# A change to a kernel

A Trainium2 kernel in Tile. Each change is traced through the code before it is run; then its result is given, and at the end why.

## The inputs

From the reference program:

~~~python
D_MODEL = 1024
BATCH = 1
SEQ = 256
DEPTH = 1
SSM_GROUP = 16
N_SSM_GROUPS = 32
SSM_WIDTH = SSM_GROUP * N_SSM_GROUPS
SSM_STATE = 64
DT_MIN = 0.001
DT_MAX = 0.1
N_HEADS = 8
HEAD_DIM = 64
ATTN_WIDTH = N_HEADS * HEAD_DIM
MOBA_BLOCK = 256
MOBA_TOPK = 3
Q_CHUNK = 128
ROPE_THETA = 10000.0
D_FF = 2816
RMS_EPS = 1e-6
NEG_INF = -1e30
IN_WIDTH = SSM_WIDTH + 3 * ATTN_WIDTH + 2 * D_MODEL
kernel_name = "hybrid_s5_moba_macaron_block"
_drawn_inputs = setup_inputs
def setup_inputs(seed: int = 0) -> dict:
    key = jax.random.key(seed)
    ks = iter(jax.random.split(key, 40))
    def nrm(shape, scale):
        return jax.random.normal(next(ks), shape, jnp.float32) * scale
    def gain(shape):
        return 1.0 + nrm(shape, 0.01)
    G, P, Hg = N_SSM_GROUPS, SSM_STATE, SSM_GROUP
    a_im_base = jnp.pi * jnp.arange(P, dtype=jnp.float32)
    return {
        "x": nrm((BATCH, SEQ, D_MODEL), 1.0),
        "ffn1_norm": gain((DEPTH, D_MODEL)),
        "ffn1_w_gate": nrm((DEPTH, D_MODEL, D_FF), D_MODEL ** -0.5),
        "ffn1_w_up": nrm((DEPTH, D_MODEL, D_FF), D_MODEL ** -0.5),
        "ffn1_w_down": nrm((DEPTH, D_FF, D_MODEL), D_FF ** -0.5),
        "mix_norm": gain((DEPTH, D_MODEL)),
        "w_in": nrm((DEPTH, D_MODEL, IN_WIDTH), D_MODEL ** -0.5),
        "ssm_a_re": -0.5 + nrm((DEPTH, G, P), 0.01),
        "ssm_a_im": a_im_base + nrm((DEPTH, G, P), 0.01),
        "ssm_b_re": nrm((DEPTH, G, P, Hg), (2.0 * Hg) ** -0.5),
        "ssm_b_im": nrm((DEPTH, G, P, Hg), (2.0 * Hg) ** -0.5),
        "ssm_c_re": nrm((DEPTH, G, Hg, P), (2.0 * P) ** -0.5),
        "ssm_c_im": nrm((DEPTH, G, Hg, P), (2.0 * P) ** -0.5),
        "ssm_d": nrm((DEPTH, SSM_WIDTH), 1.0),
        "ssm_log_dt": jax.random.uniform(next(ks), (DEPTH, G), jnp.float32, math.log(DT_MIN), math.log(DT_MAX)),
        "glu_w": nrm((DEPTH, SSM_WIDTH, SSM_WIDTH), SSM_WIDTH ** -0.5),
        "glu_b": nrm((DEPTH, SSM_WIDTH), 0.01),
        "w_branch_ssm": nrm((DEPTH, SSM_WIDTH, D_MODEL), SSM_WIDTH ** -0.5),
        "w_branch_attn": nrm((DEPTH, ATTN_WIDTH, D_MODEL), ATTN_WIDTH ** -0.5),
        "w_out": nrm((DEPTH, D_MODEL, D_MODEL), D_MODEL ** -0.5),
        "ffn2_norm": gain((DEPTH, D_MODEL)),
        "ffn2_w_gate": nrm((DEPTH, D_MODEL, D_FF), D_MODEL ** -0.5),
        "ffn2_w_up": nrm((DEPTH, D_MODEL, D_FF), D_MODEL ** -0.5),
        "ffn2_w_down": nrm((DEPTH, D_FF, D_MODEL), D_FF ** -0.5),
        "final_norm": gain((D_MODEL,)),
    }
def setup_inputs(seed=0):
    import zlib
    import numpy as np
    out = dict(_drawn_inputs(seed))
    spreads = {}
    factors = {'ffn1_norm': 8.0,
     'mix_norm': 8.0,
     'ssm_a_re': 64.0,
     'ssm_a_im': 41.36,
     'ssm_b_re': 60.816,
     'ssm_b_im': 59.384,
     'ssm_c_re': 59.76,
     'ssm_c_im': 59.6,
     'ssm_log_dt': 43.208,
     'glu_b': 200.0,
     'ffn2_norm': 199.436,
     'final_norm': 184.773}
    for name, (base, spread) in spreads.items():
        noise = np.random.default_rng([zlib.crc32(name.encode()), seed]).standard_normal(out[name].shape)
        drawn = base * np.exp(spread * noise) if base else spread * noise
        out[name] = __import__('jax').numpy.asarray(drawn.astype(out[name].dtype))
    for name, factor in factors.items():
        out[name] = (out[name] * factor).astype(out[name].dtype)
    return out
~~~

## The kernel

This version passes the check below.

~~~python
import math
from contextlib import ExitStack
import numpy as np
import concourse.bass as bass
import concourse.tile as tile
from concourse import mybir
from concourse._compat import with_exitstack
F32 = mybir.dt.float32
F32R = mybir.dt.float32r
I32 = mybir.dt.int32
AF = mybir.ActivationFunctionType
ALU = mybir.AluOpType
AX = mybir.AxisListType
PSUM = bass.MemoryType.PSUM
T = 256
D = 1024
KD = D // 128
FF = 2816
KF = FF // 128
SW = 512
NH = 8
HD = 64
NGP = 16
NC = 64
UT = 8
RB = 5
FH1, FH2 = 2, 1
RMS_EPS = 1e-6
NEG = -1e30
MAGIC = 12582912.0
TWO_PI = 2.0 * math.pi
C1 = 6.28125
C2 = math.floor((TWO_PI - C1) * 2.0 ** 18) / 2.0 ** 18
C3 = TWO_PI - C1 - C2
PI_LO = 3.1415925
TURN = 6.283185
EXP_C = [1.9875691500e-4, 1.3981999507e-3, 8.3334519073e-3, 4.1665795894e-2, 1.6666665459e-1, 5.0000001201e-1, 1.0]
RSQRT_MAGIC = float(0x5F1FFFF9)
RSQRT_A = 0.703952253
RSQRT_B = 2.38924456
_COLS = {}
_off = 0
for _n, _w in (("ident", 128), ("mask", 128), ("cos", T), ("sin", T), ("chunk", NC), ("eye32", 32),
               ("glub", 4), ("d", 4), ("are", NGP), ("aim", NGP), ("ldt", NGP)):
    _COLS[_n] = (_off, _off + _w)
    _off += _w
CONST_W = _off
@with_exitstack
def hybrid_layer(ctx: ExitStack, tc: tile.TileContext, xT, wst, consts, bc, out):
    nc = tc.nc
    V, S, G, PE = nc.vector, nc.scalar, nc.gpsimd, nc.tensor
    NU = wst.shape[0]
    cp = ctx.enter_context(tc.tile_pool(name="cp", bufs=1))
    ring = ctx.enter_context(tc.tile_pool(name="ring", bufs=RB))
    stg = ctx.enter_context(tc.tile_pool(name="stg", bufs=4))
    ev = ctx.enter_context(tc.tile_pool(name="ev", bufs=2))
    ps_m = ctx.enter_context(tc.tile_pool(name="ps_m", bufs=3, space=PSUM))
    ps_s = ctx.enter_context(tc.tile_pool(name="ps_s", bufs=2, space=PSUM))
    ps_a = ctx.enter_context(tc.tile_pool(name="ps_a", bufs=3, space=PSUM))
    ctx.enter_context(tc.manual_schedule())
    def tt(out, a, b, op=ALU.mult, eng=None):
        (eng or V).tensor_tensor(out=out, in0=a, in1=b, op=op)
    def ts(out, a, s1, op0, s2=None, op1=None, eng=None):
        if op1 is None:
            (eng or V).tensor_scalar(out=out, in0=a, scalar1=s1, scalar2=None, op0=op0)
        else:
            (eng or V).tensor_scalar(out=out, in0=a, scalar1=s1, scalar2=s2, op0=op0, op1=op1)
    def stt(out, a, s, b, op0, op1):
        V.scalar_tensor_tensor(out=out, in0=a, scalar=s, in1=b, op0=op0, op1=op1)
    def act(out, a, func=AF.Copy, **kw):
        S.activation(out=out, in_=a, func=func, **kw)
    xg = cp.tile([128, 4 * KD + KD * T], F32, name="xg")
    gn = xg[:, 0:4 * KD].rearrange("p (a k) -> p a k", a=4)
    x = xg[:, 4 * KD:].rearrange("p (k t) -> p k t", k=KD)
    cst = cp.tile([128, CONST_W], F32, name="cst")
    def const(n):
        return cst[:, _COLS[n][0]:_COLS[n][1]]
    ident = const("ident")
    ones = cp.tile([128, 128], F32, name="ones")
    V.memset(ones, 1.0)
    warm = cp.tile([128, 1], F32, name="warm")
    act(warm, ones[:, 0:1], AF.Silu)
    halfpi = cp.tile([128, 1], F32, name="halfpi")
    V.memset(halfpi, math.pi / 2)
    inv = cp.tile([128, T], F32, name="inv")
    inv_tm = cp.tile([128, 2], F32, name="inv_tm")
    nrm = cp.tile([128, 2, 2], F32, name="nrm")
    acc = cp.tile([128, T], F32, name="acc")
    staged, split = {}, {}
    state = {"load": 0, "hi": 0, "lo": 0, "back": 0, "at": -1}
    LA = RB - 1
    def cuts(n):
        return [0, 256, 512, 1024] if n == 0 else [0, 512, 1024] if n == 1 else [0, 1024]
    def load(n, i):
        if i == 0:
            staged[n] = stg.tile([128, UT * 128], F32, name="stage", tag="stage")
        c = slice(*cuts(n)[i:i + 2])
        nc.sync.dma_start(out=staged[n][:, c], in_=wst[n, :, c])
    def hi(n, i):
        if i == 0:
            split[n] = [ring.tile([128, UT * 128], F32R, name="wh", tag="wh"), None]
            split.pop(n - RB, None)
        c = slice(*cuts(n)[i:i + 2])
        act(split[n][0][:, c], staged[n][:, c])
    def lo(n, i):
        if i == 0:
            split[n][1] = ring.tile([128, UT * 128], F32R, name="wl", tag="wl")
        c = slice(*cuts(n)[i:i + 2])
        tt(split[n][1][:, c], staged[n][:, c], split[n][0][:, c], ALU.subtract)
    def load_to(u):
        while state["load"] <= min(u, NU - 1):
            load(state["load"], 0)
            state["load"] += 1
    def split_hi(u):
        while state["hi"] <= min(u, NU - 1):
            load_to(state["hi"])
            hi(state["hi"], 0)
            state["hi"] += 1
    def split_lo(u):
        while state["lo"] <= min(u, NU - 1):
            split_hi(state["lo"])
            lo(state["lo"], 0)
            staged.pop(state["lo"])
            state["lo"] += 1
    deferred = []
    hooks = {}
    def weight(n, cnt=1):
        u, s = divmod(n, UT)
        if u > state["at"]:
            state["at"] = u
            split_hi(u + LA - state["back"])
            split_lo(u + LA - 1 - state["back"])
            load_to(u + LA + 2)
            while deferred:
                deferred.pop(0)()
            if u in hooks:
                hooks.pop(u)()
        h, lo = split[u]
        return h[:, s * 128:(s + cnt) * 128], lo[:, s * 128:(s + cnt) * 128]
    pos = [0]
    def mm3(ps, n, xh, xl, start, stop):
        wh, wl = weight(n)
        PE.matmul(ps, wh, xh, start=start, stop=False)
        PE.matmul(ps, wh, xl, start=False, stop=False)
        PE.matmul(ps, wl, xh, start=False, stop=stop)
    def gemm(xh, xl, nk, ps=None):
        if ps is None:
            ps = ps_m.tile([128, T], F32, name="mm", tag="mm")
        for k in range(nk):
            mm3(ps, pos[0] + k, xh[:, k, :], xl[:, k, :], k == 0, k == nk - 1)
        pos[0] += nk
        return ps
    xh = cp.tile([128, KD, T], F32R, name="xh")
    xl = cp.tile([128, KD, T], F32R, name="xl")
    def split_x(k, g):
        act(xh[:, k, :], x[:, k, :], scale=gn[:, g, k:k + 1])
        stt(xl[:, k, :], x[:, k, :], gn[:, g, k:k + 1], xh[:, k, :], ALU.mult, ALU.subtract)
    def square(k, first, last=False):
        dst = acc if first else ev.tile([128, T], F32, name="sq", tag="sq")
        act(dst, x[:, k, :], AF.Square)
        if not first:
            tt(acc, acc, dst, ALU.add, eng=V if last else G)
    def norm(extra=None):
        pss = [ps_a.tile([128, 1], F32, name="nps", tag="at") for _ in range(2)]
        terms = [acc] if extra is None else [acc, extra]
        for n, a in enumerate(terms):
            for i in range(2):
                for o in (0, 64):
                    PE.matmul(pss[i][o:o + 64, :], a[:, i * 128 + o:i * 128 + o + 64], ones[:, 0:1],
                              start=n == 0, stop=n == len(terms) - 1)
        v, t, y = nrm[:, 0, :], nrm[:, 1, :], inv_tm
        for i in range(2):
            ts(v[:, i:i + 1], pss[i], 1.0 / D, ALU.mult, RMS_EPS, ALU.add)
        ts(y.bitcast(I32), v.bitcast(I32), -0.5, ALU.mult, RSQRT_MAGIC, ALU.add)
        tt(t, y, y)
        tt(t, t, v)
        stt(y, t, RSQRT_B, y, ALU.subtract, ALU.mult)
        tt(t, y, y)
        stt(t, t, RSQRT_A * RSQRT_A, v, ALU.mult, ALU.mult)
        ts(v, t, -0.375 * RSQRT_A, ALU.mult, 1.25 * RSQRT_A, ALU.add)
        tt(v, v, t)
        stt(y, v, 1.875 * RSQRT_A, y, ALU.subtract, ALU.mult)
    def spread(copy=True):
        dg = ev.tile([128, 2, 128], F32, name="dg", tag="sq")
        ps = ps_a.tile([128, T], F32, name="ips", tag="at")
        for i in range(2):
            ts(dg[:, i, :], ident, inv_tm[:, i:i + 1], ALU.mult)
        PE.matmul(ps, ones, dg.rearrange("p a b -> p (a b)"), start=True, stop=True)
        act(inv, ps)
        return ps
    def psum(i):
        if i % 2:
            return ps_a.tile([128, T], F32, name="mma", tag="at")
        return ps_m.tile([128, T], F32, name="mm", tag="mm")
    def ffn(pool, bg, parts, norm_at, done):
        kh = KF // parts
        for f in range(parts):
            ah = pool.tile([128, kh, T], F32R, name="ah", tag="ah")
            al = pool.tile([128, kh, T], F32R, name="al", tag="al")
            def finish(j, gs, up):
                tt(gs, gs, up)
                act(ah[:, j, :], gs)
                deferred.append(lambda o=al[:, j, :], a=gs, b=ah[:, j, :]: tt(o, a, b, ALU.subtract))
            def gated(gp):
                gs = ev.tile([128, T], F32, name="gs", tag="gs")
                tt(gs, gp, inv)
                act(gs, gs, AF.Silu)
                return gs
            for j in range(kh):
                if f == 0 and j < 2:
                    if j == 0:
                        first = [psum(i) for i in range(4)]
                        for k in range(KD):
                            for i in range(4):
                                mm3(first[i], pos[0], xh[:, k, :], xl[:, k, :], k == 0, k == KD - 1)
                                pos[0] += 1
                            if k == norm_at:
                                norm()
                        if norm_at is None:
                            norm()
                        spread()
                    gs = gated(first[2 * j])
                    finish(j, gs, first[2 * j + 1])
                else:
                    gs = gated(gemm(xh, xl, KD, psum(0)))
                    finish(j, gs, gemm(xh, xl, KD, psum(1)))
                bg(1.5)
            for m in range(KD):
                ps = gemm(ah, al, kh)
                t = ev.tile([128, T], F32, name="dn", tag="sg")
                stt(t, ps, 0.5, inv, ALU.mult, ALU.mult)
                tt(x[:, m, :], t, x[:, m, :], ALU.add)
                if f == parts - 1:
                    done(m)
                bg(0.8)
    def s5_build(pool, tab):
        bct = pool.tile([128, 4, NGP, 32], F32, name="bct")
        def fetch():
            nc.sync.dma_start(out=cst, in_=consts)
            nc.sync.dma_start(out=bct, in_=bc.rearrange("p (a g n) -> p a g n", a=4, g=NGP))
        hooks[2] = fetch
        br, bi, cr, ci = (bct[:, i] for i in range(4))
        sm = pool.tile([128, 48, NGP], F32, name="sm")
        ki = pool.tile([128, NGP], I32, name="ki")
        names = {}
        def s(n):
            if n not in names:
                names[n] = len(names)
            return sm[:, names[n], :]
        def pts(out, a, s1, op0, s2=None, op1=None):
            ts(out, a, s1, op0, s2, op1, eng=G)
        def ptt(out, a, b, op=ALU.mult):
            tt(out, a, b, op, eng=G)
        def pstt(out, a, s1, b, op0, op1):
            pts(s("tmp"), a, s1, op0)
            ptt(out, s("tmp"), b, op1)
        def exp(dst, src):
            a, b, r, p = s("ea"), s("eb"), s("er"), s("ep")
            pts(a, src, 88.0, ALU.min, -87.0, ALU.max)
            pts(b, a, 1.0 / math.log(2.0), ALU.mult, MAGIC, ALU.add)
            pts(b, b, MAGIC, ALU.subtract)
            pstt(r, b, -0.693359375, a, ALU.mult, ALU.add)
            pstt(r, b, 2.12194440e-4, r, ALU.mult, ALU.add)
            pts(p, r, EXP_C[0], ALU.mult)
            for c in EXP_C[1:]:
                pstt(p, p, c, r, ALU.add, ALU.mult)
            pts(p, p, 1.0, ALU.add)
            pts(ki, b, 127.0, ALU.add, 8388608.0, ALU.mult)
            ptt(dst, p, ki.bitcast(F32))
        def reduce(dst, src, t):
            pts(t, src, 1.0 / TWO_PI, ALU.mult, MAGIC, ALU.add)
            pts(t, t, MAGIC, ALU.subtract)
            pstt(dst, t, -C1, src, ALU.mult, ALU.add)
            pstt(dst, t, -C2, dst, ALU.mult, ALU.add)
            pstt(dst, t, -C3, dst, ALU.mult, ALU.add)
        yield 0.0
        are, aim = const("are"), const("aim")
        dt, y, t = s("dt"), s("y"), s("t")
        exp(dt, const("ldt"))
        ptt(t, aim, dt)
        reduce(y, t, s("k"))
        phi = s("phi")
        pts(t, y, 4.0, ALU.mult)
        reduce(phi, t, s("k"))
        pts(y, y, PI_LO, ALU.min, -PI_LO, ALU.max)
        u, uh, ul = s("u"), s("uh"), s("ul")
        pts(u, phi, 1.0 / TWO_PI, ALU.mult)
        pts(uh, u, 48.0, ALU.add)
        pts(uh, uh, 48.0, ALU.subtract)
        ptt(ul, u, uh, ALU.subtract)
        yk = s("yk")
        ptt(t, are, dt)
        mag = s("mag")
        exp(mag, t)
        den = s("den")
        ptt(den, are, are)
        ptt(t, aim, aim)
        ptt(den, den, t, ALU.add)
        sn, cs = s("sn"), s("cs")
        yield 8.0
        act(yk, y, AF.Abs)
        act(sn, y, AF.Sin)
        act(cs, yk, AF.Sin, scale=-1.0, bias=halfpi)
        m2, m4 = s("m2"), s("m4")
        ptt(m2, mag, mag)
        ptt(m4, m2, m2)
        pr, pi = {}, {}
        for d in range(1, 5):
            pr[d], pi[d] = s(f"pr{d}"), s(f"pi{d}")
        ptt(pr[1], mag, cs)
        ptt(pi[1], mag, sn)
        def cmul(o, a, b):
            ptt(s("q1"), pr[a], pr[b])
            ptt(s("q2"), pi[a], pi[b])
            ptt(s("q3"), pr[a], pi[b])
            ptt(s("q4"), pi[a], pr[b])
            ptt(pr[o], s("q1"), s("q2"), ALU.subtract)
            ptt(pi[o], s("q3"), s("q4"), ALU.add)
        nr, fr, fi = s("nr"), s("fr"), s("fi")
        V.reciprocal(out=den, in_=den)
        pts(nr, pr[1], -1.0, ALU.add)
        ptt(s("q1"), nr, are)
        ptt(s("q2"), pi[1], aim)
        ptt(s("q3"), pi[1], are)
        ptt(s("q4"), nr, aim)
        ptt(s("q1"), s("q1"), s("q2"), ALU.add)
        ptt(s("q3"), s("q3"), s("q4"), ALU.subtract)
        ptt(fr, s("q1"), den)
        ptt(fi, s("q3"), den)
        cmul(2, 1, 1)
        cmul(3, 2, 1)
        cmul(4, 2, 2)
        npr, npi = {}, {}
        for d in range(1, 5):
            npr[d], npi[d] = s(f"npr{d}"), s(f"npi{d}")
            pts(npr[d], pr[d], -1.0, ALU.mult)
            pts(npi[d], pi[d], -1.0, ALU.mult)
        shape = [128, NGP, NC]
        t1 = pool.tile(shape, F32, name="t1", tag="t1")
        t2 = pool.tile(shape, F32, name="t2", tag="t2")
        ch = const("chunk")[:, None, :].to_broadcast(shape)
        C = tab.tile(shape, F32, name="rotc", tag="rotc")
        Sn = tab.tile(shape, F32, name="rots", tag="rots")
        tt(C, uh[:, :, None].to_broadcast(shape), ch)
        yield 1.2
        tt(Sn, ul[:, :, None].to_broadcast(shape), ch)
        yield 1.2
        tt(t1, C, Sn, ALU.add)
        yield 1.2
        ts(t1, t1, MAGIC, ALU.add, MAGIC, ALU.subtract)
        yield 0.7
        tt(t1, C, t1, ALU.subtract)
        yield 1.2
        tt(t1, t1, Sn, ALU.add)
        yield 1.2
        act(t2, t1, AF.Abs)
        act(Sn, t1, AF.Sin, scale=TURN)
        act(C, t2, AF.Sin, scale=-TURN, bias=halfpi)
        M4 = tab.tile(shape, F32, name="m4t", tag="m4t")
        G.tensor_copy(M4, m4[:, :, None].to_broadcast(shape))
        G.memset(M4[:, :, 0:1], 0.0)
        yield 0.1
        w = [128, NGP, 32]
        q1 = pool.tile(w, F32, name="q1", tag="t1")
        q2 = pool.tile(w, F32, name="q2", tag="t2")
        def bcast(a):
            return a[:, :, None].to_broadcast(w)
        def cpair(dst, ar, ai, br_, bi_, op):
            n = ar.shape[1]
            a1, a2 = q1[:, :n], q2[:, :n]
            tt(a1, ar, br_)
            tt(a2, ai, bi_)
            tt(dst, a1, a2, op)
        bbr = pool.tile(w, F32, name="bbr")
        bbi = pool.tile(w, F32, name="bbi")
        cpair(bbr, br, bi, bcast(fr), bcast(fi), ALU.subtract)
        yield 1.9
        cpair(bbi, bi, br, bcast(fr), bcast(fi), ALU.add)
        yield 1.9
        Rt = [tab.tile([128, NGP, 128], F32, name=f"rt{i}", tag=f"rt{i}") for i in range(2)]
        Rp = pool.tile([128, 8, 4, 32], F32, name="rp")
        CA = [tab.tile([128, NGP, 5, 32], F32, name=f"ca{i}") for i in range(2)]
        Tt = tab.tile([128, NGP, 4, 32], F32, name="tt")
        G.memset(Tt, 0.0)
        def fill_r(part, half):
            sl = slice(8 * half, 8 * half + 8)
            w8 = [128, 8, 32]
            def b8(a):
                return a[:, sl, None].to_broadcast(w8)
            for e in range(4):
                o = Rp[:, :, 3 - e, :]
                if e == 0:
                    act(o, (bbr, bbi)[part][:, sl])
                elif part == 0:
                    cpair(o, bbr[:, sl], bbi[:, sl], b8(pr[e]), b8(pi[e]), ALU.subtract)
                else:
                    cpair(o, bbr[:, sl], bbi[:, sl], b8(pi[e]), b8(pr[e]), ALU.add)
                yield 1.0 if e else 0.1
        def turn_r(part, half):
            for b in range(2):
                ps = ps_s.tile([128, 4, 128], F32, name="rps", tag="s5")
                for i in range(4):
                    PE.transpose(ps[:, i, :], Rp[:, 4 * b + i].rearrange("p a b -> p (a b)"), ident)
                g0 = 8 * half + 4 * b
                act(Rt[part][:, g0:g0 + 4, :], ps)
                yield 0.3
        g1 = pool.tile(w, F32, name="g1")
        g2 = pool.tile(w, F32, name="g2")
        def fill_c(part):
            for e in range(5):
                o = CA[part][:, :, e, :]
                if e == 0:
                    ts(o, (cr, ci)[part], 1.0 if part == 0 else -1.0, ALU.mult, eng=G)
                    continue
                ptt(g1, cr, bcast((pr, npi)[part][e]))
                ptt(g2, ci, bcast((pi, npr)[part][e]))
                ptt(o, g1, g2, (ALU.subtract, ALU.add)[part])
        fill_c(0)
        fill_c(1)
        for part in range(2):
            for half in range(2):
                yield from fill_r(part, half)
                yield 2.0
                yield from turn_r(part, half)
        kps = ps_s.tile([128, 4, 128], F32, name="kps", tag="s5")
        for j in range(4):
            for part in range(2):
                for q in range(4):
                    PE.matmul(kps[32 * q:32 * q + 32, j, :], (bbr, bbi)[part][:, 4 * j + q, :],
                              CA[part][:, 4 * j + q, 0:4, :].rearrange("p a b -> p (a b)"),
                              start=part == 0, stop=part == 1)
        yield 1.9
        ed = pool.tile([128, 4, 32], F32, name="ed")
        tt(ed, const("eye32")[:, None, :].to_broadcast([128, 4, 32]),
           const("d")[:, :, None].to_broadcast([128, 4, 32]))
        tt(kps[:, :, 0:32], kps[:, :, 0:32], ed, ALU.add)
        yield 1.9
        Tv = Tt.rearrange("p (j q) t n -> p j q (t n)", q=4)
        for q in range(4):
            for sh in range(4):
                act(Tv[32 * sh:32 * sh + 32, :, q, 32 * sh:128], kps[32 * q:32 * q + 32, :, 0:128 - 32 * sh])
            yield 0.5
        tab_out.update(C=C, S=Sn, M4=M4, Rt=Rt, CA=CA, T=Tt)
    tab_out = {}
    def mixer(pool, tab):
        C, Sn, M4, Rt, CA, Tt = (tab_out[n] for n in ("C", "S", "M4", "Rt", "CA", "T"))
        def token_major(name, side):
            acc2 = [ps_m.tile([128, 512], F32, name=name, tag="mm") for _ in range(2)]
            for k in range(KD):
                wh, wl = weight(pos[0], 4)
                for i in range(2):
                    sl = slice(i * 128, (i + 1) * 128)
                    PE.matmul(acc2[i], xh[:, k, sl], wh, start=k == 0, stop=False)
                    PE.matmul(acc2[i], xh[:, k, sl], wl, start=False, stop=False)
                    PE.matmul(acc2[i], xl[:, k, sl], wh, start=False, stop=k == KD - 1)
                pos[0] += 4
                if k in side:
                    side[k]()
            return acc2
        up = token_major("up", {2: norm})
        spread()
        cosi, sini = const("cos"), const("sin")
        U = pool.tile([128, NGP, 2, 32], F32, name="U")
        for i in range(2):
            us = pool.tile([128, 512], F32, name="us5", tag="us5", bufs=2)
            act(us, up[i], scale=inv_tm[:, i:i + 1])
            V.transpose(out=U[:, :, i, :], in_=us.rearrange("p (g n) -> p g n", g=NGP))
        Uc = U.rearrange("p g i c -> p g (i c)")
        tt(cosi, cosi, inv)
        tt(sini, sini, inv)
        Wr = pool.tile([128, NGP, NC], F32, name="Wr", tag="Wr")
        Wi = pool.tile([128, NGP, NC], F32, name="Wi", tag="Wi")
        W2r, W2i = Wr, Wi
        X = tab.tile([128, 2, NGP, NC], F32, name="X", tag="rt0")
        Xr, Xi = X[:, 0], X[:, 1]
        G.memset(Xr[:, :, 0:1], 0.0)
        G.memset(Xi[:, :, 0:1], 0.0)
        def enter_state(h):
            sl = slice(8 * h, 8 * h + 8)
            bp = [ps_s.tile([128, 8, NC], F32, name="bps", tag="s5") for _ in range(2)]
            for g2 in range(2):
                o = slice(64 * g2, 64 * g2 + 64)
                for gp in range(8):
                    for part in range(2):
                        PE.matmul(bp[part][o, gp, :], Rt[part][:, 8 * h + gp, o], Uc[:, 8 * h + gp, :],
                                  start=True, stop=True)
            t1 = pool.tile([128, 8, NC], F32, name="z1", tag="z1", bufs=2)
            t2 = pool.tile([128, 8, NC], F32, name="z2", tag="z2", bufs=2)
            tt(t1, bp[0], C[:, sl])
            tt(t2, bp[1], Sn[:, sl])
            tt(Wr[:, sl], t1, t2, ALU.add)
            t1 = pool.tile([128, 8, NC], F32, name="z1", tag="z1", bufs=2)
            t2 = pool.tile([128, 8, NC], F32, name="z2", tag="z2", bufs=2)
            tt(t1, bp[1], C[:, sl])
            tt(t2, bp[0], Sn[:, sl])
            tt(Wi[:, sl], t1, t2, ALU.subtract)
        def flat(a):
            return a.rearrange("p g c -> p (g c)")
        def scan(h):
            sl = slice(8 * h, 8 * h + 8)
            for a, b in ((Wr, W2r), (Wi, W2i)):
                V.tensor_tensor_scan(out=flat(b[:, sl]), data0=flat(M4[:, sl]), data1=flat(a[:, sl]), initial=0.0,
                                     op0=ALU.mult, op1=ALU.add)
        def leave_state(h):
            sl = slice(8 * h, 8 * h + 8)
            n = NC - 1
            for dst, a, b, op, eng in ((Xr, W2r, W2i, ALU.subtract, V), (Xi, W2i, W2r, ALU.add, G)):
                t1 = pool.tile([128, 8, NC], F32, name="z1", tag="z1", bufs=2)
                t2 = pool.tile([128, 8, NC], F32, name="z2", tag="z2", bufs=2)
                tt(t1[:, :, 0:n], a[:, sl, 0:n], C[:, sl, 0:n], eng=eng)
                tt(t2[:, :, 0:n], b[:, sl, 0:n], Sn[:, sl, 0:n], eng=eng)
                tt(dst[:, sl, 1:NC], t1[:, :, 0:n], t2[:, :, 0:n], op, eng=eng)
        yt = {}
        def s5_out(j):
            yp = ps_s.tile([128, 4, 4, 32], F32, name="yps", tag="s5")
            ypf = yp.rearrange("p g t n -> p g (t n)")
            for gg in range(4):
                for term in range(3):
                    for par in range(2):
                        gp = 2 * (4 * j + gg) + par
                        if term == 0:
                            l, r = Xr[:, gp, :], CA[0][:, gp, 1:5, :]
                        elif term == 1:
                            l, r = Xi[:, gp, :], CA[1][:, gp, 1:5, :]
                        else:
                            l, r = Uc[:, gp, :], Tt[:, gp]
                        PE.matmul(ypf[64 * par:64 * par + 64, gg, :], l, r.rearrange("p a b -> p (a b)"),
                                  start=term == 0, stop=term == 2)
            yg = pool.tile([128, 4, 4, 32], F32, name="yg", tag="us5", bufs=2)
            act(yg.rearrange("p t g n -> p g t n"), yp, AF.Gelu_apprx_tanh)
            return yg
        def s5_turn(j, yg):
            if j == 0:
                yhl = tab.tile([128, 2, 4, T], F32R, name="yhl", tag="rt1")
                yt["h"], yt["l"] = yhl[:, 0], yhl[:, 1]
                yt["f"] = pool.tile([128, 4, T], F32, name="yf", tag="qks")
            yp = ps_s.tile([128, 4, 2, 2, 32], F32, name="ytp", tag="s5")
            for t in range(4):
                PE.transpose(yp[:, t].rearrange("p a i c -> p (a i c)"), yg[:, t].rearrange("p g n -> p (g n)"), ident)
            sl = slice(2 * j, 2 * j + 2)
            for i in range(2):
                act(yt["f"][:, sl, i * 128:(i + 1) * 128].rearrange("p a (t c) -> p a t c", t=4),
                    yp[:, :, :, i, :].rearrange("p t a c -> p a t c"))
            act(yt["h"][:, sl, :], yt["f"][:, sl, :])
            tt(yt["l"][:, sl, :], yt["f"][:, sl, :], yt["h"][:, sl, :], ALU.subtract)
        raw = {}
        def qk(name):
            raw[name + "s"] = pool.tile([128, 4, T], F32, name=name + "s", tag="qks")
            if name == "q":
                raw["q"] = qz.rearrange("p (m e) t -> p m e t", e=2)[:, :, 0, :]
            else:
                raw["k"] = pool.tile([128, 4, T], F32, name="k", tag="k")
            for m in range(4):
                ps = gemm(xh, xl, KD)
                act(raw[name][:, m, :], ps)
                yield
            for b in range(4):
                o = b ^ 1
                S.dma_start(out=raw[name + "s"][32 * b:32 * b + 32], in_=raw[name][32 * o:32 * o + 32])
            yield
        qz = pool.tile([128, NH, T], F32, name="qz")
        G.memset(qz.rearrange("p (m e) t -> p m e t", e=2)[0:64, :, 1, :], 0.0)
        def rope_q(m):
            t1 = pool.tile([128, T], F32, name="r1", tag="z1", bufs=2)
            t2 = pool.tile([128, T], F32, name="r2", tag="z2", bufs=2)
            tt(t1, raw["q"][:, m, :], cosi)
            tt(t2, raw["qs"][:, m, :], sini, eng=G)
            for e in range(2):
                o = slice(64 * e, 64 * e + 64)
                tt(qz[o, 2 * m + e, :], t1[o], t2[o], ALU.add)
            G.memset(qz[64:128, 2 * m, :], 0.0)
        def rope_k(m):
            t1 = pool.tile([128, T], F32, name="r1", tag="z1", bufs=2)
            t2 = pool.tile([128, T], F32, name="r2", tag="z2", bufs=2)
            tt(t1, raw["k"][:, m, :], cosi)
            tt(t2, raw["ks"][:, m, :], sini, eng=G)
            tt(raw["k"][:, m, :], t1, t2, ALU.add)
        mask = const("mask")
        at = {}
        def scores(h):
            sp = ps_a.tile([128, 3, 128], F32, name="sps", tag="at")
            kt = raw["k"][:, h // 2, :]
            PE.matmul(sp[:, 0, :], qz[:, h, 0:128], kt[:, 0:128], start=True, stop=True)
            PE.matmul(sp[:, 1:3, :].rearrange("p a b -> p (a b)"), qz[:, h, 128:256], kt, start=True, stop=True)
            dg = sp[:, 0:3:2, :]
            tt(dg, dg, mask[:, None, :].to_broadcast([128, 2, 128]), ALU.add)
            mx = ev.tile([128, 2], F32, name="mx", tag="mx")
            V.tensor_reduce(out=mx[:, 0:1], in_=sp[:, 0, :], axis=AX.X, op=ALU.max)
            V.tensor_reduce(out=mx[:, 1:2], in_=sp[:, 1:3, :].rearrange("p a b -> p (a b)"), axis=AX.X, op=ALU.max)
            ts(mx, mx, -0.125, ALU.mult)
            pt = pool.tile([128, 3, 128], F32, name="pt", tag="pt", bufs=3)
            sm = ev.tile([128, 2], F32, name="sme", tag="sme")
            act(pt[:, 0, :], sp[:, 0, :], AF.Exp, scale=0.125, bias=mx[:, 0:1], accum_out=sm[:, 0:1])
            act(pt[:, 1:3, :].rearrange("p a b -> p (a b)"), sp[:, 1:3, :].rearrange("p a b -> p (a b)"), AF.Exp,
                scale=0.125, bias=mx[:, 1:2], accum_out=sm[:, 1:2])
            return pt, sm
        def normalise(pt, sm):
            V.reciprocal(out=sm, in_=sm)
            act(pt[:, 0, :], pt[:, 0, :], scale=sm[:, 0:1])
            act(pt[:, 1:3, :], pt[:, 1:3, :], scale=sm[:, 1:2])
        def turn_p(pt):
            pp = ps_a.tile([128, 3, 128], F32, name="ptp", tag="at")
            for b in range(3):
                PE.transpose(pp[:, b, :], pt[:, b, :], ident)
            pq = pool.tile([128, 3, 128], F32, name="pq", tag="pq", bufs=3)
            act(pq, pp)
            return pq
        def pv(m, pqs):
            op = ps_a.tile([128, T], F32, name="ops", tag="at")
            for e in range(2):
                h = 2 * m + e
                PE.matmul(op[64 * e:64 * e + 64, :], at["v"][:, 0, 64 * h:64 * h + 64],
                          pqs[e][:, 0:2, :].rearrange("p a b -> p (a b)"), start=True, stop=False)
            for e in range(2):
                h = 2 * m + e
                PE.matmul(op[64 * e:64 * e + 64, 128:256], at["v"][:, 1, 64 * h:64 * h + 64],
                          pqs[e][:, 2, :], start=False, stop=True)
            act(at["h"][:, m, :], op)
            tt(at["l"][:, m, :], op, at["h"][:, m, :], ALU.subtract)
        sgb = pool.tile([128, KD, T], F32, name="sgb")
        at["h"] = at["l"] = None
        pend, pqs, ygs = {}, {}, {}
        gq = qk("q")
        gk = qk("k")
        for m in range(3):
            next(gq)
        enter_state(0)
        next(gq)
        next(gq)
        enter_state(1)
        scan(0)
        for m in range(4):
            next(gk)
            rope_q(m)
            if m == 1:
                scan(1)
        next(gk)
        def score(h):
            pend[h] = scores(h)
        def turn(h):
            pqs[h] = turn_p(pend.pop(h)[0])
        def norm_p(h):
            normalise(*pend[h])
        def weigh(m):
            pv(m, [pqs.pop(2 * m), pqs.pop(2 * m + 1)])
        def s5(j):
            ygs[j] = s5_out(j)
        vp = token_major("vp", {1: lambda: rope_k(0), 2: lambda: rope_k(1), 3: lambda: rope_k(2), 4: lambda: rope_k(3),
                                6: lambda: score(0)})
        at["v"] = tab.tile([128, 2, 512], F32, name="vsb", tag="m4t")
        score(1)
        norm_p(0)
        for i in range(2):
            act(at["v"][:, i, :], vp[i], scale=inv_tm[:, i:i + 1])
        leave_state(0)
        leave_state(1)
        at["h"] = tab.tile([128, 4, T], F32R, name="oh", tag="rotc")
        at["l"] = tab.tile([128, 4, T], F32R, name="ol", tag="rots")
        side = {m: [] for m in range(8)}
        for m in range(8):
            if m in (3, 5, 7):
                side[m] += [(weigh, (m - 3) // 2)]
            side[m] += [(turn, m)]
            if m < 6:
                side[m] += [(score, m + 2)]
            if m < 7:
                side[m] += [(norm_p, m + 1)]
        side[4] += [(s5, 0)]
        side[5] += [(s5, 1)]
        side[6] += [(lambda h: s5_turn(h, ygs[h]), 0)]
        side[7] += [(lambda h: s5_turn(h, ygs[h]), 1)]
        for m in range(8):
            ps = gemm(xh, xl, KD)
            tt(sgb[:, m, :], ps, inv)
            for f, h in side[m]:
                f(h)
        zh = pool.tile([128, 4, T], F32R, name="zh", tag="Wr")
        zl = pool.tile([128, 4, T], F32R, name="zl", tag="Wi")
        for m in range(4):
            ps = gemm(yt["h"], yt["l"], 4)
            if m == 0:
                weigh(3)
            for q in (2 * m, 2 * m + 1):
                act(sgb[:, q, :], sgb[:, q, :], AF.Sigmoid)
            sg = ev.tile([128, T], F32, name="sg", tag="sg")
            act(sg, ps, AF.Sigmoid, bias=const("glub")[:, m:m + 1])
            tt(sg, sg, yt["f"][:, m, :])
            act(zh[:, m, :], sg)
            tt(zl[:, m, :], sg, zh[:, m, :], ALU.subtract)
        for m in range(8):
            ps = gemm(at["h"], at["l"], 4)
            tt(sgb[:, m, :], sgb[:, m, :], ps)
        gs = {}
        def gate(m):
            ps = gemm(xh, xl, KD)
            gs[m] = ev.tile([128, T], F32, name="gs", tag="gs")
            tt(gs[m], ps, inv)
            act(gs[m], gs[m], AF.Sigmoid)
        gate(0)
        for m in range(8):
            if m < 7:
                gate(m + 1)
            ps = gemm(zh, zl, 4)
            t = gs.pop(m)
            tt(t, t, ps)
            tt(sgb[:, m, :], t, sgb[:, m, :], ALU.add)
            for q in ([m] if m == 7 else range(7) if m == 6 else []):
                act(xh[:, q, :], sgb[:, q, :])
                tt(xl[:, q, :], sgb[:, q, :], xh[:, q, :], ALU.subtract)
    def load_x(k0, k1):
        c = slice(0 if k0 == 0 else 4 * KD + k0 * T, 4 * KD + k1 * T)
        nc.sync.dma_start(out=xg[:, c], in_=xT[:, c])
    load_x(0, 1)
    load(0, 0)
    load(0, 1)
    load_x(1, 2)
    load(0, 2)
    load_x(2, 4)
    load(1, 0)
    load(1, 1)
    load_x(4, 6)
    load(2, 0)
    load_x(6, 8)
    load(3, 0)
    for k, parts in ((0, ((0, 0), (0, 1))), (1, ((0, 2),)), (2, ((1, 0),)), (3, ((1, 1),)), (4, ()), (5, ((2, 0),)),
                     (6, ()), (7, ((3, 0),))):
        split_x(k, 0)
        for n, i in parts:
            hi(n, i)
            lo(n, i)
        if k >= 4:
            square(k - 4, k == 4, True)
    for k in range(4, KD):
        square(k, False, True)
    state.update(load=4, hi=4, lo=4)
    def idle(n):
        pass
    with tc.tile_pool(name="tab", bufs=1) as tab:
        with tc.tile_pool(name="f1", bufs=1) as f1:
            gen = s5_build(f1, tab)
            next(gen)
            def after_ffn1(m):
                split_x(m, 1)
                square(m, m == 0, m == KD - 1)
            owed = [0.0]
            def bg(budget):
                owed[0] += budget
                while owed[0] > 0:
                    owed[0] -= next(gen, 1e9)
            ffn(f1, bg, FH1, None, after_ffn1)
            for _ in gen:
                pass
        with tc.tile_pool(name="mx", bufs=1) as mxp:
            mixer(mxp, tab)
            for m in range(8):
                ps = gemm(xh, xl, KD)
                tt(x[:, m, :], ps, x[:, m, :], ALU.add)
                square(m, m == 0, m == KD - 1)
    with tc.tile_pool(name="f2", bufs=1) as f2:
        for k in range(KD):
            split_x(k, 2)
        last = ev.tile([128, T], F32, name="last", tag="us")
        def after_ffn2(m):
            if m < KD - 1:
                square(m, m == 0)
            else:
                tt(last, x[:, m, :], x[:, m, :])
            act(x[:, m, :], x[:, m, :], scale=gn[:, 3, m:m + 1])
        ffn(f2, idle, FH2, 4, after_ffn2)
        norm(last)
        ips = spread()
        for k in range(KD):
            tt(x[:, k, :], x[:, k, :], *((inv, ALU.mult, G) if k in (2, 5, 7) else (ips,)))
        for k in range(0, KD, 2):
            nc.sync.dma_start(out=out[:, k:k + 2, :], in_=x[:, k:k + 2, :])
def _perm():
    col = np.arange(T)
    i, r = np.divmod(col, 128)
    s, c = np.divmod(r, 32)
    return i * 128 + 4 * c + s
def _feature_perm():
    f = np.arange(SW)
    ft, r = np.divmod(f, 128)
    j, par = np.divmod(ft, 2)
    gg, n = np.divmod(r, 32)
    gp = 2 * (4 * j + gg) + par
    return gp * 32 + n
def _tiles(w):
    k, n = w.shape
    return w.reshape(k // 128, 128, n // 128, 128).transpose(0, 2, 1, 3)
def kernel(**inputs):
    import concourse.bacc as _bacc
    from concourse.bass_utils import run_bass_kernel_spmd as _run
    a = {n: np.asarray(v) for n, v in inputs.items()}
    perm, fp = _perm(), _feature_perm()
    def cols(w):
        t = _tiles(w)
        return t.transpose(1, 0, 2, 3).reshape(-1, 128, 128)
    def rows(w):
        return _tiles(w).reshape(-1, 128, 128)
    def swiglu_w(n, parts):
        kh = KF // parts
        g, u = _tiles(a[n + "_w_gate"][0]), _tiles(a[n + "_w_up"][0])
        gu = np.stack([g.transpose(1, 0, 2, 3), u.transpose(1, 0, 2, 3)], axis=1)
        dn = a[n + "_w_down"][0]
        seq = []
        for f in range(parts):
            part = gu[f * kh:(f + 1) * kh]
            if f == 0:
                seq.append(part[:2].transpose(2, 0, 1, 3, 4).reshape(-1, 128, 128))
                part = part[2:]
            seq += [part.reshape(-1, 128, 128), cols(dn[f * kh * 128:(f + 1) * kh * 128])]
        return seq
    wi = a["w_in"][0]
    o = np.cumsum([0, SW, NH * HD, NH * HD, NH * HD, D, D])
    wu, wq, wk, wv, wgs, wga = (wi[:, o[i]:o[i + 1]] for i in range(6))
    glu = a["glu_w"][0][fp][:, fp]
    gates = cols(wgs).reshape(KD, KD, 128, 128)
    branch = cols(a["w_branch_ssm"][0][fp]).reshape(KD, 4, 128, 128)
    mixed = [gates[0]]
    for m in range(KD):
        mixed += [gates[m + 1], branch[m]] if m < KD - 1 else [branch[m]]
    stream = swiglu_w("ffn1", FH1) + [
        rows(wu), cols(wq), cols(wk), rows(wv), cols(wga), cols(glu),
        cols(a["w_branch_attn"][0])] + mixed + [cols(a["w_out"][0])] + swiglu_w("ffn2", FH2)
    wst = np.concatenate(stream, axis=0)
    nu = wst.shape[0] // UT
    wst = np.ascontiguousarray(wst.reshape(nu, UT, 128, 128).transpose(0, 2, 1, 3)).reshape(nu, 128, UT * 128)
    xT = a["x"][0][perm].T.reshape(KD, 128, T).transpose(1, 0, 2).reshape(128, -1)
    gains = np.concatenate([a[n].reshape(KD, 128).T for n in ("ffn1_norm", "mix_norm", "ffn2_norm", "final_norm")], axis=1)
    pos = perm.astype(np.float32)
    freq = (np.float32(10000.0) ** (-np.arange(0, HD, 2, dtype=np.float32) / np.float32(HD))).astype(np.float32)
    ang = (pos[None, :] * freq[:, None]).astype(np.float32)
    cos, sin = np.cos(ang), np.sin(ang)
    p128 = perm[:128]
    mask = np.where(p128[None, :] <= p128[:, None], np.float32(0.0), np.float32(NEG))
    def pairs(w):
        return np.broadcast_to(w, (NGP * 2, 64)).reshape(NGP, 128).T
    parts = {
        "ident": np.eye(128), "mask": mask, "cos": np.tile(cos, (4, 1)),
        "sin": np.concatenate([-sin, sin, -sin, sin]), "chunk": np.broadcast_to(np.arange(NC), (128, NC)),
        "eye32": np.tile(np.eye(32), (4, 1)), "glub": a["glu_b"][0][fp].reshape(4, 128).T,
        "d": a["ssm_d"][0].reshape(4, 128).T, "are": pairs(a["ssm_a_re"][0]), "aim": pairs(a["ssm_a_im"][0]),
        "ldt": pairs(a["ssm_log_dt"][0][:, None]),
    }
    consts = np.concatenate([parts[n].astype(np.float32) for n in _COLS], axis=1)
    def padded(w):
        z = np.zeros((NGP, 2, 64, 2, 16), np.float32)
        w = w.reshape(NGP, 2, 64, 16)
        for g in range(2):
            z[:, g, :, g, :] = w[:, g]
        return z.reshape(NGP, 128, 32).transpose(1, 0, 2).reshape(128, -1)
    bc = np.concatenate([padded(a["ssm_b_re"][0]), padded(a["ssm_b_im"][0]),
                         padded(a["ssm_c_re"][0].transpose(0, 2, 1)), padded(a["ssm_c_im"][0].transpose(0, 2, 1))], axis=1)
    host = {"xT": np.concatenate([gains, xT], axis=1), "wst": wst, "consts": consts, "bc": bc}
    nc = _bacc.Bacc("TRN2", target_bir_lowering=False, num_devices=1)
    arrays, args = {}, []
    for n, v in host.items():
        v = np.ascontiguousarray(v, dtype=np.float32)
        arrays[f"in_{n}_dram"] = v
        args.append(nc.dram_tensor(f"in_{n}_dram", v.shape, F32, kind="ExternalInput").ap())
    args.append(nc.dram_tensor("out_0_dram", (128, KD, T), F32, kind="ExternalOutput").ap())
    with tile.TileContext(nc) as tc:
        hybrid_layer(tc, *args)
    r = _run(nc, [arrays], core_ids=[0])
    got = r.results[0]["out_0_dram"]
    y = np.empty((T, D), np.float32)
    y[perm] = got.transpose(2, 1, 0).reshape(T, D)
    return y.reshape(1, T, D)
~~~

## The check

Each version is built for the chip and then run in the instruction-level simulator with its race detector on. The run must end, and the outputs must be finite and agree with the reference within bounds. A version can fail by a data race, a semaphore race, a deadlock, NaN or inf, wrong values, a read of memory that it has not written, or a refusal by the build. The simulator fills memory that was never written with NaN and refuses most reads of bytes that still belong to an earlier tile. Tile gives a tile its slot at its first write; tiles of one tag take their slots in the order in which the code first writes them, while other ready work may be reordered; a deadlock over slots is found when the kernel is built. The race detector takes semaphore waits and drains, with what follows from them, as order. Queue order serves between TensorE's matmuls and transposes, except in the row-tile case below; on another engine it does not order a compute instruction's write after an earlier compute instruction's read, whatever the distance. It also counts as data races, when nothing orders them, two engines on one PSUM bank and 32-partition quadrant, reads included; two matmuls from different row tiles of one tiling mode into one bank and quadrant; and two Pool instructions in which different Q7 cores both read or both write the same 16 partitions, the cores being counted from each operand's start partition. A wait on an engine's compute instruction covers its earlier compute instructions. Most reads of SBUF or PSUM bytes last written under another tensor's name are refused, padding included.

## Change 1, to the kernel above

~~~diff
--- before.py
+++ after.py
@@ -161,8 +161,12 @@
         if not first:
             tt(acc, acc, dst, ALU.add, eng=V if last else G)
     def norm(extra=None):
-        pss = [ps_a.tile([128, 1], F32, name="nps", tag="at") for _ in range(2)]
-        terms = [acc] if extra is None else [acc, extra]
+        if extra is None:
+            ps = ps_a.tile([128, 2], F32, name="nps", tag="at")
+            pss, terms = [ps[:, 0:1], ps[:, 1:2]], [acc]
+        else:
+            pss = [ps_a.tile([128, 1], F32, name="nps", tag="at") for _ in range(2)]
+            terms = [acc, extra]
         for n, a in enumerate(terms):
             for i in range(2):
                 for o in (0, 64):
@@ -202,7 +206,7 @@
                 act(ah[:, j, :], gs)
                 deferred.append(lambda o=al[:, j, :], a=gs, b=ah[:, j, :]: tt(o, a, b, ALU.subtract))
             def gated(gp):
-                gs = ev.tile([128, T], F32, name="gs", tag="gs")
+                gs = ev.tile([128, T], F32, name="gs", tag="gs", bufs=3)
                 tt(gs, gp, inv)
                 act(gs, gs, AF.Silu)
                 return gs
@@ -216,13 +220,21 @@
                                 pos[0] += 1
                             if k == norm_at:
                                 norm()
+                            if norm_at is not None and k == norm_at + 2:
+                                spread()
                         if norm_at is None:
                             norm()
-                        spread()
+                    if norm_at is None:
+                        continue
                     gs = gated(first[2 * j])
                     finish(j, gs, first[2 * j + 1])
                 else:
-                    gs = gated(gemm(xh, xl, KD, psum(0)))
+                    gate = gemm(xh, xl, KD, psum(0))
+                    if f == 0 and j == 2 and norm_at is None:
+                        spread()
+                        for i in range(2):
+                            finish(i, gated(first[2 * i]), first[2 * i + 1])
+                    gs = gated(gate)
                     finish(j, gs, gemm(xh, xl, KD, psum(1)))
                 bg(1.5)
             for m in range(KD):
@@ -458,7 +470,6 @@
                     side[k]()
             return acc2
         up = token_major("up", {2: norm})
-        spread()
         cosi, sini = const("cos"), const("sin")
         U = pool.tile([128, NGP, 2, 32], F32, name="U")
         for i in range(2):
@@ -466,8 +477,6 @@
             act(us, up[i], scale=inv_tm[:, i:i + 1])
             V.transpose(out=U[:, :, i, :], in_=us.rearrange("p (g n) -> p g n", g=NGP))
         Uc = U.rearrange("p g i c -> p g (i c)")
-        tt(cosi, cosi, inv)
-        tt(sini, sini, inv)
         Wr = pool.tile([128, NGP, NC], F32, name="Wr", tag="Wr")
         Wi = pool.tile([128, NGP, NC], F32, name="Wi", tag="Wi")
         W2r, W2i = Wr, Wi
@@ -622,7 +631,11 @@
         pend, pqs, ygs = {}, {}, {}
         gq = qk("q")
         gk = qk("k")
-        for m in range(3):
+        next(gq)
+        spread()
+        tt(cosi, cosi, inv)
+        tt(sini, sini, inv)
+        for m in range(2):
             next(gq)
         enter_state(0)
         next(gq)
@@ -693,7 +706,7 @@
         gs = {}
         def gate(m):
             ps = gemm(xh, xl, KD)
-            gs[m] = ev.tile([128, T], F32, name="gs", tag="gs")
+            gs[m] = ev.tile([128, T], F32, name="gs", tag="gs", bufs=3)
             tt(gs[m], ps, inv)
             act(gs[m], gs[m], AF.Sigmoid)
         gate(0)
~~~

### Trace

1. The diff, hunk by hunk.
- `norm`: without `extra`, one `ps_a` tile [128,2], tag "at", replaces two [128,1] tiles. `pss` becomes its two columns.
- `gated`: tag "gs" of `ev` goes from 2 to 3 slots of [128,256] F32.
- `ffn`, first block: ffn2 (`norm_at` 4) calls `spread()` at k == 6. ffn1 (`norm_at` None) calls `norm()` and leaves j = 0 and 1 by `continue`, which also skips their `bg(1.5)`.
- `ffn`, else branch: in ffn1 at j == 2 the gate gemm is issued first, then `spread()`, then both postponed `finish` calls.
- `mixer`: `spread()` and the scaling of `cosi` and `sini` move behind the first `next(gq)`. The loop that follows runs 2 trips instead of 3.
- `gate(m)`: the same "gs" tag, also `bufs=3`.

2. Does the second column's `start=True` in `norm` harm the first? The matmuls run i=0 at o=0 and 64, then i=1 at o=0 and 64, each with start and stop both true because there is one term. The Trainium skill's page "PSUM — Partial Sum Buffer" says the first matmul clears bits, not data, over the bank and quadrants. Nothing accumulates, so column 0 survives. All contractions use 128 rows, so no different row tiles meet. The V reads come after all four matmuls in program order, and same-bank pairs on two engines within one tensor are serialized. This closes.

3. PSUM slots in ffn1. `first` is mm, at, mm, at: 2 of 3 slots in `ps_m` and 2 of 3 in `ps_a`. `norm` takes the third "at" slot and `ts(v[:, i:i+1], pss[i], ...)` frees it. At j=2 `gemm(..., psum(0))` takes the third "mm" slot. `spread` takes the third "at" slot. The up gemm then needs an "at" slot, which is released by `tt(gs, gs, up)` for i=0. That instruction depends on `first[0]`, `first[1]` and `inv`, all produced by PE work issued before the up gemm. No cycle.

4. The "gs" slots and `deferred`. `first` consumes weights 0..31, units 0 to 3. The j=2 gate is unit 4. After it come gs for i=0, gs for i=1 and gs for j=2: three tiles, while the two deferred subtractions that read the first two are emitted only at unit 5, in the up gemm. With three slots all three can be written. At unit 5 the flush emits the reads of the first two. At j=3 the gate gemm enters unit 6 and flushes the j=2 read before the fourth gs is written. The last trip, j=10, is flushed by the first down gemm, which begins on a unit boundary because each j takes 16 weights. This closes.

5. Ring waits. Unit 5 calls `split_hi(9)`, whose slot belonged to unit 4, the j=2 gate gemm. That gemm writes a free PSUM slot and waits for neither `inv` nor a later split. No cycle on S or V.

6. Who writes `ident` before `spread` in ffn1? `hooks[2]` issues `nc.sync.dma_start(out=cst, in_=consts)` at unit 2, and `spread` is now traced after unit 4. `next(gen)` runs before `ffn`, so the hook exists. The skipped `bg` only delays the generator, which `for _ in gen: pass` drains. This closes.

7. ffn2. `norm()` at k=4 frees its slot through V. `spread()` at k=6 uses it, with `first[1]` and `first[3]` in the other two. `spread` opens its own bank, so the open accumulations keep their bits. `inv` is complete before `gated(first[0])`.

8. Mixer. Between the old and new places of `spread`, `inv` is not read: `us` uses `inv_tm`, and `act(raw[name][:, m, :], ps)` needs no `inv`. `cosi` is first used in `rope_q`, later. Trips of `gq`: 1 + 2 before `enter_state(0)`, then 2, five as before. The "up" tiles hold two "mm" slots and q's gemm takes the third. This closes.

9. Space, since three slots of 1024 B now stand where two did. Long-lived pools, per partition, small tiles padded to 32 B:
- `cp`: xg 8320, cst 920*4 = 3680, ones 512, four small tiles 128, inv 1024, acc 1024, xh and xl 16384; total 31072.
- `ring`: 2 tags * 5 * 4096 = 40960. `stg`: 4 * 4096 = 16384.
- `ev` after: sq 2048, gs 3072, sg 2048, us 2048, mx 64, sme 64; total 9344 (8320 before).
Sum: 97760.
- `tab`: rotc, rots, m4t 12288; rt0, rt1 16384; ca0, ca1 20480; tt 8192; total 57344. With it: 155104.

10. The two phases under `tab`. `f1`: bct 8192, sm 3072, ki 64, t1 and t2 8192, bbr and bbi 4096, rp 4096, g1 and g2 4096, ed 512, ah and al 22528; total 54848. Phase total 209952.
`mx`: U 4096, us5 4096, Wr and Wi 8192, z1 and z2 8192, qks 4096, k 4096, qz 8192, pt 4608, pq 4608, sgb 8192; total 58368. Phase total 213472.
The page "SBUF — State Buffer" gives 224 KiB less 16 KiB of descriptor scratch, about 208 KiB, which is 212992. Before the change the mixer phase stood at 212448, 544 B below that. After it, the same phase is 480 B above.

11. Can a tag escape that sum? `X`, `yhl`, `vsb`, `oh` and `ol` reuse tab tags at equal size; `zh`, `zl`, `yf` and `yg` reuse mixer tags at equal size. Those are counted once. The "us" tag is used only in the ffn2 phase, but it lives in `ev`, which is open throughout. Its single tile is counted with the pool's two slots. If only one were reserved, the total would be 212448 and would fit. The printed rule is that a tag shares `bufs` slots, which gives 213472.

12. Weighing. Values, slots, banks and orders all close. The riskiest new order is the third gs tile ahead of the deferred reads, and `bufs=3` closes it. That same slot pushes the mixer phase past the usable partition by 480 B. The fault would be met at build, before anything runs. What remains uncertain is how exactly the builder counts near the limit. The forecast is a refusal for lack of space.

Verdict before the run: the build refuses it (chance of passing: 40 in 100).

### Result

The version was refused by the build.

~~~text
ValueError: Not enough space for pool "mx" with 57 kb per partition, max_allocated=0 in MemoryType.SB. There was 56.375 kb per partition left
  Pool allocated at kernel.py:766
  line 877, in kernel: hybrid_layer(tc, *args)
~~~

## Trying a fix

Steps 9 to 11 found this: the 57 kb of "mx" are the trace's 58368 B, against 56.375 kb, 57728 B, left. At least 640 B must go. `last`, alone in "us" of the always-open `ev`, is needed only in ffn2, so `f2` can hold it.

~~~diff
--- before.py
+++ after.py
@@ -773,5 +773,5 @@
         for k in range(KD):
             split_x(k, 2)
-        last = ev.tile([128, T], F32, name="last", tag="us")
+        last = f2.tile([128, T], F32, name="last", tag="us")
         def after_ffn2(m):
             if m < KD - 1:
~~~

With its two "us" slots gone, `ev` shrinks by 2048 B. The room for "mx" becomes 59776 B against 58368 B, 1408 B spare; had only one slot been reserved, 384 B would remain. `f2` grows to 45056 + 1024 B after `tab` and "mx" have closed, so it fits. `norm(last)` lies inside the `f2` block. The third "gs" slot stays. The main risk is a fault in the new order of `spread` that the refusal hid; steps 2 to 8 hold on recounting. Chance of passing: 90 in 100.

The patched version passed the check.

The pass confirms that the patched version builds, "mx" now fits, and the moved `spread` calls bring no fault that the check sees; it was not run on a chip. The exact spare space is not shown. The patch cures the fault and gives up no part of the change. Keeping `last` in `ev` with `bufs=1` would free 1024 B, leaving 384 B by the same sum, but was not run.

## Why change 1 failed

The deciding rule is that a tag reserves its `bufs` slots for as long as its pool is open. It comes from the printed tag rule and the nesting of the pools in the code: `ev` is still open while the mixer's pool is placed. Before the change the third "gs" slot was absent, and the mixer phase fitted with 384 B to spare.

On a chip. The build refuses this version, so no program exists and nothing reaches a chip.

The trace in hindsight. The forecast of a refusal was right, by the right cause. Steps 9 to 11 decided it; their pool sums recount exactly.

The limit in step 10 is too high: "about 208 KiB, which is 212992". The message implies 155104 + 57728 = 212832 B, 160 less. So "544 B below that" should be 384, and "480 B above", with the "by 480 B" of step 12, should be 640. What holds the 160 B is not printed.

The result bears out step 12's forecast near the limit and fits the count of two "us" slots in step 11 better than a count of one: with one slot, 154080 B would be taken before "mx", and the limit of step 10 would leave 58912 B, enough for it. Step 3 names the wrong release for the up gemm's "at" slot, which the patch's statement that steps 2 to 8 hold passed over. The slot of `spread` is freed by `act(inv, ps)`, and `tt(gs, gs, up)` for i=0 comes later, since its input needs `inv`. There is no cycle with either release, so the step's conclusion stands. The refused build never reached a run, so it said nothing of the values and orders in steps 2 to 8. The patched version keeps those hunks and passed, which agrees with their finding that values, slots and orders close.

To carry over. When a change raises `bufs` on a tag of a pool that stays open across phases, add up in bytes every phase opened under it, with each tag at its full slot count, since the spare room in the tightest phase may be under one tile.
